# A change to a kernel

A Trainium2 kernel in Tile. Each change is traced through the code before it is run; then its result is given, and at the end why.

## The inputs

From the reference program:

~~~python
D_MODEL = 1024
BATCH = 1
SEQ = 256
DEPTH = 2
N_MIXERS = 2
N_CONV_LAYERS = (DEPTH + 1) // 2
N_ATTN_LAYERS = DEPTH // 2
N_HEADS = 16
HEAD_DIM = D_MODEL // N_HEADS
MOBA_BLOCK = 256
MOBA_TOP_K = 3
Q_CHUNK = 64
CONV_WIDTH = 31
D_FF = 4 * D_MODEL
N_MOD = 6
EPS = 1e-6
kernel_name = "hybrid_conv_moba_adaln_trunk"
_drawn_inputs = setup_inputs
def setup_inputs(seed: int = 0) -> dict:
    key = jax.random.key(seed)
    ks = iter(jax.random.split(key, 32))
    nrm = lambda shape, s: jax.random.normal(next(ks), shape, jnp.float32) * s
    D = D_MODEL
    return {
        "x": nrm((BATCH, SEQ, D), 1.0),
        "c": nrm((BATCH, D), 1.0),
        "ada_w": nrm((DEPTH, D, N_MOD * D), 0.5 * D ** -0.5),
        "ada_b": nrm((DEPTH, N_MOD * D), 0.02),
        "mix_norm_g": 1.0 + nrm((DEPTH, D), 0.1),
        "mlp_norm_g": 1.0 + nrm((DEPTH, D), 0.1),
        "conv_w_in": nrm((N_CONV_LAYERS, D, 2 * D), D ** -0.5),
        "conv_b_in": nrm((N_CONV_LAYERS, 2 * D), 0.02),
        "conv_dw": nrm((N_CONV_LAYERS, CONV_WIDTH, D), CONV_WIDTH ** -0.5),
        "conv_dw_b": nrm((N_CONV_LAYERS, D), 0.02),
        "conv_ln_g": 1.0 + nrm((N_CONV_LAYERS, D), 0.1),
        "conv_ln_b": nrm((N_CONV_LAYERS, D), 0.02),
        "conv_w_out": nrm((N_CONV_LAYERS, D, D), D ** -0.5),
        "conv_b_out": nrm((N_CONV_LAYERS, D), 0.02),
        "attn_w_qkv": nrm((N_ATTN_LAYERS, D, 3 * D), D ** -0.5),
        "attn_q_norm_g": 1.0 + nrm((N_ATTN_LAYERS, HEAD_DIM), 0.1),
        "attn_k_norm_g": 1.0 + nrm((N_ATTN_LAYERS, HEAD_DIM), 0.1),
        "attn_w_o": nrm((N_ATTN_LAYERS, D, D), D ** -0.5),
        "mlp_w1": nrm((DEPTH, D, D_FF), D ** -0.5),
        "mlp_w2": nrm((DEPTH, D_FF, D), D_FF ** -0.5),
    }
def setup_inputs(seed=0):
    import zlib
    import numpy as np
    out = dict(_drawn_inputs(seed))
    spreads = {}
    factors = {'conv_b_in': 8.0,
     'conv_dw_b': 7.632,
     'conv_ln_b': 8.0,
     'conv_b_out': 8.0,
     'attn_q_norm_g': 8.0,
     'attn_k_norm_g': 6.435}
    for name, (base, spread) in spreads.items():
        noise = np.random.default_rng([zlib.crc32(name.encode()), seed]).standard_normal(out[name].shape)
        drawn = base * np.exp(spread * noise) if base else spread * noise
        out[name] = __import__('jax').numpy.asarray(drawn.astype(out[name].dtype))
    for name, factor in factors.items():
        out[name] = (out[name] * factor).astype(out[name].dtype)
    return out
~~~

## The kernel

This version passes the check below. Parts that the changes do not touch are left out, as marked.

~~~python
from contextlib import ExitStack
import concourse.bass as bass
import concourse.tile as tile
from concourse import mybir
from concourse.masks import make_identity
from concourse._compat import with_exitstack
F32 = mybir.dt.float32
F32R = mybir.dt.float32r
I32 = mybir.dt.int32
AF = mybir.ActivationFunctionType
OP = mybir.AluOpType
AX = mybir.AxisListType
P = 128
S = 256
D = 1024
KT = D // P
FF = 4096
H = 16
DH = 64
TAPS = 31
EPS = 1e-6
NE = S + 2
PE_CONV = (4, 5, 6, 7, 2, 3)
DVE_CONV = (0, 1)
@with_exitstack
def trunk(ctx, tc, x, c, ada_w, ada_b, mix_g, mlp_g, w_in, b_in, dw, dw_b, ln_g, ln_b, w_out, b_out,
          w_qkv, qn_g, kn_g, w_o, w1, w2, out):
    nc = tc.nc
    sy, act, dve, pool, pe = nc.sync, nc.scalar, nc.vector, nc.gpsimd, nc.tensor
    ctx.enter_context(tc.manual_schedule(engines={mybir.EngineType.PE}))
    const = ctx.enter_context(tc.tile_pool(name="const", bufs=1))
    wp = ctx.enter_context(tc.tile_pool(name="wp", bufs=3))
    work = ctx.enter_context(tc.tile_pool(name="work", bufs=3))
# ... lines 34 to 40 stand in the diff
        return axp.tile([P, 512], F32, name=name, tag="a1", bufs=1)
    def mm_bank(name):
        return mmp.tile([P, 512], F32, name=name, tag="mm")
    clock = [0]
    later = []
    def at(d, f):
        later.append((clock[0] + d, f))
    def tick():
        clock[0] += 1
        due = [x for x in later if x[0] <= clock[0]]
        later[:] = [x for x in later if x[0] > clock[0]]
        for _, f in sorted(due, key=lambda x: x[0]):
            f()
    def drain():
        while later:
            tick()
    cctx = ExitStack()
    cp = cctx.enter_context(tc.tile_pool(name="conv", bufs=1))
    sctx = ExitStack()
    sp = sctx.enter_context(tc.tile_pool(name="start", bufs=1))
    ident = const.tile([P, P], F32, name="ident")
    make_identity(nc, ident)
# ... lines 63 to 65 left out
    def stage(name, parts, eng):
        rows = sp.tile([P, P], F32, name=name + "r")
# ... lines 68 to 77 left out
    def stage_t(name, rows):
        n = rows.shape[0]
        ps = aux("vt")
        pe.transpose(ps[:, :n], rows, ident[:n, :n])
        cols[name] = const.tile([P, n], F32, name=name)
        dve.tensor_copy(cols[name], ps[:, :n])
    def V(name, i=0, n=1):
        t, at_ = VEC[name]
        return cols[t][:, at_ + i:at_ + i + n]
    rows_a = stage("va", [("c", v128(c), 8)], sy)
    xt = sp.tile([P, 2, D], F32, name="xt", tag="xt")
    for t in range(2):
        sy.dma_start(xt[:, t], x[0, t * P:(t + 1) * P, :])
    warm = small.tile([P, 1], F32, name="warm")
    dve.memset(warm, 0.0)
    act.activation(warm, warm, AF.Sigmoid)
    rows_b = stage("vb", [("mix", v128(mix_g), 16), ("adab", v128(ada_b), 96)], act)
# ... lines 95 to 100 stand in the diff
    ones4 = const.tile([P, P], F32, name="ones4")
    pool.memset(ones4, 1.0 / 512)
    ones1 = const.tile([P, 1], F32, name="ones1")
    pool.memset(ones1, 1.0)
    onesD = const.tile([P, 1], F32, name="onesD")
    pool.memset(onesD, 1.0 / D)
    hsel = const.tile([P, 32], F32, name="hsel")
# ... lines 108 to 110 left out
    xT = const.tile([P, KT, S], F32, name="xT")
    xh = const.tile([P, KT, NE], F32R, name="xh")
    xl = const.tile([P, KT, NE], F32R, name="xl")
    pool.memset(xh[:, :, S:].bitcast(F32), 0.0)
    pool.memset(xl[:, :, S:].bitcast(F32), 0.0)
    rs_ext = const.tile([P, NE], F32, name="rs_ext")
    pool.memset(rs_ext, 1.0)
    mod = const.tile([P, 2, 6, KT], F32, name="mod")
    gm = const.tile([P, 2, 2, KT], F32, name="gm")
    sel4 = const.tile([P, 4], F32, name="sel4")
    sel = const.tile([P, 32], F32, name="sel")
    def rsqrt(v, n):
# ... lines 123 to 125 left out
        dve.tensor_scalar(i, v.bitcast(I32), 1, None, op0=OP.logical_shift_right)
        dve.tensor_scalar(y.bitcast(I32), i, -1.0, float(0x5F3759DF), op0=OP.mult, op1=OP.add)
        for _ in range(3):
            dve.tensor_mul(t, y, y)
            dve.scalar_tensor_tensor(t, t, -0.5, v, op0=OP.mult, op1=OP.mult)
            dve.scalar_tensor_tensor(y, t, 1.5, y, op0=OP.add, op1=OP.mult)
        return y
    def raw():
        return wp.tile([P, 2048], F32, name="raw", bufs=5)
    def load(src):
        r = raw()
        sy.dma_start(r, src)
        return r
    def split(r, pool_kt=3, parts=1):
        wh = wp.tile([P, 2048], F32R, name="wh")
        wl = wp.tile([P, 2048], F32R, name="wl")
        n = 2048 // parts
        for a in range(0, 2048, n):
            act.copy(wh[:, a:a + n], r[:, a:a + n])
            m = a + n - 256 * pool_kt
            dve.tensor_sub(wl[:, a:m], r[:, a:m], wh[:, a:m].bitcast(F32))
            if pool_kt:
                pool.tensor_tensor(wl[:, m:a + n], r[:, m:a + n], wh[:, m:a + n].bitcast(F32), op=OP.subtract)
        return wh, wl
    def kmajor(src):
        return src.rearrange("(k p) n -> p k n", p=P)
    def mm3(ps, wh, wl, ah, al, start, stop, **kw):
        pe.matmul(ps, wh, ah, start=start, stop=False, **kw)
        pe.matmul(ps, wh, al, start=False, stop=False, **kw)
        pe.matmul(ps, wl, ah, start=False, stop=stop, **kw)
    def ada_store(l, v, i0, n, ps):
# ... lines 157 to 163 left out
        if v in (1, 4):
            g = V("mix" if v == 1 else "mlp", 8 * l + i0, n)
            dve.scalar_tensor_tensor(gm[:, l, v // 4, i0:i0 + n], m, 1.0, g, op0=OP.add, op1=OP.mult)
    def ada_q(l, v, q, r):
        r = r.rearrange("p (k n) -> p k n", k=KT)
        ps = aux("ada")
        for k in range(KT):
            g = k % 4
            pe.matmul(ps[32 * g:32 * g + 32, 0:256], cond[:, k, :], r[:, k, :], start=(k < 4), stop=(k >= 4),
                      tile_position=(0, 32 * g), skip_group_check=True)
        rs = work.tile([P, 256], F32, name="ada_s", bufs=2)
        act.copy(rs, ps[:, :256])
        def fin():
            pc = aux("adac")
            for i in range(2):
                pe.matmul(pc[:, i:i + 1], rs[:, i * P:(i + 1) * P], ones1, start=True, stop=True)
            ada_store(l, v, 2 * q, 2, pc[:, :2])
        return fin
    def gemv4(ps, vec32, r, first, last):
        for g in range(4):
            pe.matmul(ps[32 * g:32 * g + 32, 0:256], vec32, r[:, 256 * g:256 * g + 256], start=first, stop=last,
                      tile_position=(0, 32 * g), skip_group_check=True)
    def gemv4_copy(ps):
        rs = work.tile([P, 256], F32, name="ada_s", bufs=2)
        act.copy(rs, ps[:, :256])
        return rs
    def gemv4_cols(rs):
        pc = aux("adac")
        for i in range(2):
            pe.matmul(pc[:, 4 * i:4 * i + 4], rs[:, i * P:(i + 1) * P], sel4, start=True, stop=True)
        return pc[:, :8].rearrange("p (i g) -> p g i", i=2)
    ada_ps = {}
    def ada_load(l, v, kp):
        return load(kmajor(ada_w[l, 2 * kp * P:(2 * kp + 2) * P, v * D:(v + 1) * D]))
    def ada_pe(l, v, kp):
        r = ada_load(l, v, kp)
        if kp == 0:
            ada_ps[l, v] = held("ada")
        for j in range(2):
            gemv4(ada_ps[l, v], cond[:, 2 * kp + j, :], r[:, 1024 * j:1024 * j + 1024],
                  kp == 0 and j == 0, kp == 3 and j == 1)
        if kp == 3:
            rs = gemv4_copy(ada_ps[l, v])
            return lambda: ada_store(l, v, 0, KT, gemv4_cols(rs))
    def ada_dve(l, v, kp):
        r = ada_load(l, v, kp)
        if kp == 0:
            ada_ps[l, v] = work.tile([P, D], F32, name="ada_a", bufs=2)
        for c0 in (0, 512):
            a = ada_ps[l, v][:, c0:c0 + 512]
            for j in range(2):
                k = 2 * kp + j
                w = r[:, 1024 * j + c0:1024 * j + c0 + 512]
                if k == 0:
                    dve.tensor_scalar(a, w, cond[:, k, 0:1], None, op0=OP.mult)
                else:
                    dve.scalar_tensor_tensor(a, w, cond[:, k, 0:1], a, op0=OP.mult, op1=OP.add)
        def fin():
            pc = aux("adac")
            for i in range(KT):
                pe.matmul(pc[:, i:i + 1], ada_ps[l, v][:, i * P:(i + 1) * P], ones1, start=True, stop=True)
# ... lines 225 to 236 stand in the diff
        dve.tensor_scalar(v0, ssq, 1.0 / D, EPS, op0=OP.mult, op1=OP.add)
        r0 = rsqrt(v0, 2)
        for i in range(0, KT, 2):
            ps = aux("xtp")
            for j in range(2):
# ... lines 242 to 248 stand in the diff
    def conv_loads():
# ... lines 250 to 259 stand in the diff
    def conv_consts(Dr, dwr):
        ps = aux("dqp")
        for i in range(KT):
            pe.matmul(ps[:, 32 * i:32 * i + 32], Dr[:, i, :], ident[:32, :32], start=True, stop=True)
        dve.tensor_copy(dq.rearrange("p a b -> p (a b)"), ps[:, :256])
        ps = aux("dwp")
# ... lines 266 to 291 stand in the diff
        for q in range(8):
            for g in range(4):
                pe.matmul(ps[32 * g:32 * g + 32, :S], W[:, g, q, :], G[:, g, 4 * q:4 * q + S],
                          start=(q == 0), stop=(q == 7), tile_position=(0, 32 * g))
        act.activation(vT[:, i, :], ps[:, :S], AF.Identity, bias=V("dw_b", i))
    def conv_dve(i):
        u, v = UT[i], vT[:, i, :]
        dve.tensor_scalar(v, u[:, 0:S], dwT[:, i, 0:1], V("dw_b", i), op0=OP.mult, op1=OP.add)
        for t in range(1, TAPS):
            dve.scalar_tensor_tensor(v, u[:, t:t + S], dwT[:, i, t:t + 1], v, op0=OP.mult, op1=OP.add)
    def load_q(v, q):
        return load(kmajor(ada_w[0, :, v * D + q * 256:v * D + (q + 1) * 256]))
    def load_in(kp, hf):
        r = sp.tile([P, 2048], F32, name="keep", bufs=4) if hf == 0 else raw()
        for j in range(2):
            sy.dma_start(r[:, 1024 * j:1024 * j + 1024].rearrange("p (a n) -> p a n", a=2),
# ... lines 308 to 310 left out
    def put_h1(i):
        g = gm[:, 0, 0, i:i + 1]
        act.activation(xh[:, i, :S], xnT[:, i, :], AF.Copy, scale=g)
        dve.scalar_tensor_tensor(xl[:, i, :S], xnT[:, i, :], g, xh[:, i, :S].bitcast(F32), op0=OP.mult, op1=OP.subtract)
    def put_h2(i):
        h = sp.tile([P, S], F32, name="h", bufs=3)
        dve.tensor_scalar(h, xnT[:, i, :], gm[:, 0, 0, i:i + 1], mod[:, 0, 0, i:i + 1], op0=OP.mult, op1=OP.add)
        act.copy(xh[:, i, :S], h)
        dve.tensor_sub(xl[:, i, :S], h, xh[:, i, :S].bitcast(F32))
    def in_mm(kp, wh, wl, outs):
        ns = (0, 4, 1, 5, 2, 6, 3, 7)
        order = [(n, j) for n in ns for j in range(2)] if kp == 3 else [(n, j) for j in range(2) for n in ns]
        for m, (n, j) in enumerate(order):
            i = 2 * kp + j
            o = 1024 * j + n * P
            mm3(outs[n], wh[:, o:o + P], wl[:, o:o + P], xh[:, i, :S], xl[:, i, :S],
                start=(i == 0 and n % 2 == 0), stop=(i == KT - 1), skip_group_check=True)
            if m % 4 == 3:
                tick()
    banks = [mm_bank("ci") for _ in range(4)]
    half = [b[:, j * S:(j + 1) * S] for b in banks for j in range(2)]
# ... lines 332 to 338 stand in the diff
    dve.tensor_add(sel, sel, ident[:, 64:96])
    dve.tensor_add(sel, sel, ident[:, 96:128])
    for i in range(KT):
        dve.tensor_mul(xnT[:, i, :], xT[:, i, :], r0ps[:, :S])
        if i < 2:
            put_h1(i)
    def scale_h(q):
        fin = ada_q(0, 1, q, rq[1, q])
        def go():
            fin()
# ... lines 349 to 363 stand in the diff
        if kp < 3:
            rq[1, kp + 1] = load_q(1, kp + 1)
            keep.append(load_in(kp + 1, 0))
        else:
            rq[0, 0] = load_q(0, 0)
        wh, wl = split(keep[kp], 0 if kp < 2 else 3, 2 if kp < 2 else 1)
        if kp < 3:
            scale_h(kp + 1)
        in_mm(kp, wh, wl, half)
        if kp == 0:
            rows_c = stage("vc", [("b_in", v128(b_in), 16), ("dw_b", v128(dw_b), 8), ("ln_g", v128(ln_g), 8),
                                  ("ln_b", v128(ln_b), 8), ("b_out", v128(b_out), 8), ("mlp", v128(mlp_g), 16),
                                  ("qn", qn_g, 1), ("kn", kn_g, 1)], pool)
            lw = conv_loads()
    ev = sp.tile([P, 8, S], F32, name="ev", tag="xt")
    for b in range(4):
        (act.copy if b % 2 else dve.tensor_copy)(ev[:, 2 * b:2 * b + 2, :].rearrange("p a b -> p (a b)"), banks[b])
    banks = [mm_bank("ci") for _ in range(4)]
    half2 = [b[:, j * S:(j + 1) * S] for b in banks for j in range(2)]
# ... lines 383 to 389 stand in the diff
            rq[0, kp + 1] = load_q(0, kp + 1)
        wh, wl = split(r)
# ... lines 392 to 422 stand in the diff
    for n, i in enumerate(order[:4]):
# ... lines 424 to 443 stand in the diff
    dve.tensor_mul(vv[:, 4:6], vv[:, 0:2], vv[:, 0:2])
    dve.tensor_sub(vv[:, 6:8], vv[:, 2:4], vv[:, 4:6])
    rl = rsqrt(vv[:, 6:8], 2)
# ... lines 447 to 453 stand in the diff
    yh = lp.tile([P, KT, S], F32R, name="yh")
    yl = lp.tile([P, KT, S], F32R, name="yl")
    for i in range(KT):
        dve.tensor_sub(vT[:, i, :], vT[:, i, :], rps[:, :S])
        dve.tensor_mul(vT[:, i, :], vT[:, i, :], rps[:, S:])
        act.activation(vT[:, i, :], vT[:, i, :], AF.Silu, bias=V("ln_b", i), scale=V("ln_g", i))
        dve.tensor_copy(yh[:, i, :], vT[:, i, :])
        dve.tensor_sub(yl[:, i, :], vT[:, i, :], yh[:, i, :].bitcast(F32))
    gqk = const.tile([P, 1], F32, name="gqk")
    dve.scalar_tensor_tensor(gqk, V("qn"), DH ** -0.5, V("kn"), op0=OP.mult, op1=OP.mult)
    gb = const.tile([P, KT], F32, name="gb")
    dve.tensor_mul(gb, mod[:, 0, 2, :], V("b_out", 0, 8))
    for i in range(KT):
        dve.tensor_scalar(xT[:, i, :], xT[:, i, :], gb[:, i:i + 1], None, op0=OP.add)
    def norm_prep(l, m, i, acc):
        if i == 0:
            act.activation(acc, xT[:, i, :], AF.Square)
        else:
            q = work.tile([P, S], F32, name="nsq")
            act.activation(q, xT[:, i, :], AF.Square)
            pool.tensor_tensor(acc, acc, q, op=OP.add)
        g = gm[:, l, m, i:i + 1]
        act.activation(xh[:, i, :S], xT[:, i, :], AF.Copy, scale=g)
        dve.scalar_tensor_tensor(xl[:, i, :S], xT[:, i, :], g, xh[:, i, :S].bitcast(F32), op0=OP.mult, op1=OP.subtract)
    def norm_shift(l, v):
        sh = mod[:, l, v, :]
        act.copy(xh[:, :, S], sh)
        dve.tensor_sub(xl[:, :, S], sh, xh[:, :, S].bitcast(F32))
    def norm_scale(acc):
        box = []
        def sums():
            ps = aux("nss")
# ... lines 486 to 488 left out
            dve.tensor_scalar(v, ps[:, :2], EPS, None, op0=OP.add)
            box.append(rsqrt(v, 2))
        def spread():
            ps = aux("nrs")
            for t in range(2):
                pe.transpose(ps[:, t * P:(t + 1) * P], box[0][:, t:t + 1].to_broadcast([P, P]), ident)
            dve.tensor_copy(rs_ext[:, :S], ps[:, :S])
        at(2, sums)
        at(3, spread)
    scaled = []
    def kouter(src, ah, al, gate, l, m):
        banks = [mm_bank("ko") for _ in range(4)]
        o8 = [b[:, j * S:(j + 1) * S] for b in banks for j in range(2)]
        for kp in range(4):
            wh, wl = split(load(kmajor(src[2 * kp * P:(2 * kp + 2) * P, :])))
# ... lines 504 to 506 left out
            for m_, (n, j) in enumerate(nj):
                i = 2 * kp + j
                o = 1024 * j + n * P
                mm3(o8[n], wh[:, o:o + P], wl[:, o:o + P], ah[:, i, :], al[:, i, :],
                    start=(i == 0 and n % 2 == 0), stop=(i == KT - 1), skip_group_check=True)
                if m_ % 8 == 7 and kp < 3:
                    tick()
        acc = work.tile([P, S], F32, name="acc", bufs=2)
        norm_shift(l, 3)
        for n in range(KT):
            dve.scalar_tensor_tensor(xT[:, n, :], o8[n], gate[:, n:n + 1], xT[:, n, :], op0=OP.mult, op1=OP.add)
            norm_prep(l, m, n, acc)
        norm_scale(acc)
    kouter(w_out[0], yh, yl, mod[:, 0, 2, :], 0, 1)
# ... lines 521 to 526 stand in the diff
                f()
# ... lines 528 to 534 stand in the diff
                s = mp.tile([P, S], F32, name="s2", bufs=4)
                act.activation(s, t[:, :S], AF.Relu, bias=t[:, S:S + 1])
# ... lines 537 to 544 stand in the diff
                    for k in range(KT):
# ... lines 546 to 557 stand in the diff
                ps = mm_bank("m2")
                for kc in range(4):
                    wh, wl = split(load(kmajor(w2[l, kc * D:(kc + 1) * D, b * 256:(b + 1) * 256])), 5 if l == 0 else 4)
                    for j in range(2):
                        for k in range(KT):
                            o = 256 * k + P * j
                            kk = kc * KT + k
                            mm3(ps[:, j * S:(j + 1) * S], wh[:, o:o + P], wl[:, o:o + P], sh[:, kk, :], sl[:, kk, :],
                                start=(kk == 0 and j == 0), stop=(kk == FF // P - 1), skip_group_check=True)
                        tick()
                    fill()
                for j in range(2):
                    n = 2 * b + j
                    dve.scalar_tensor_tensor(xT[:, n, :], ps[:, j * S:(j + 1) * S], mod[:, l, 5, n:n + 1], xT[:, n, :],
                                             op0=OP.mult, op1=OP.add)
                    if l == 0:
                        norm_prep(1, 0, n, acc)
                def put_out(b=b):
                    po = aux("ot")
                    for j in range(2):
                        for t in range(2):
                            pe.transpose(po[:, t * 256 + j * P:t * 256 + (j + 1) * P],
                                         xT[:, 2 * b + j, t * P:(t + 1) * P], ident)
                    o = mp.tile([P, 512], F32, name="ot", bufs=1)
                    act.copy(o, po)
                    sy.dma_start(out[0, :, b * 256:(b + 1) * 256].rearrange("(t p) n -> p t n", p=P),
                                 o.rearrange("p (t n) -> p t n", t=2))
                if l == 1:
                    at(1, put_out)
# ... lines 587 to 592 left out
    seq = [lambda l=l, v=v, q=q: ada_dve(l, v, q) for l, v in seq for q in range(4)]
    slots = [[] for _ in range(32)]
    for n, f in enumerate(seq):
        slots[n * 29 // len(seq)].append(f)
    mlp(0, slots)
    with tc.tile_pool(name="attn", bufs=1) as ap:
# ... lines 599 to 601 left out
                  allow_small_or_imprecise_dtypes=True)
        for a, w, base in ((0, 128, 0), (128, 256, 128)):
            pool.affine_select(dist[:, a:a + w], dist[:, a:a + w], pattern=[[-1, w]], base=base, channel_multiplier=1,
                               compare_op=OP.is_ge, fill=-1e30)
        slopes = ap.tile([P, H], F32, name="slopes")
        for h in range(H):
            pool.memset(slopes[:, h:h + 1], 2.0 ** (-8.0 * (h + 1) / H))
# ... lines 609 to 614 stand in the diff
                self.po = None
            def stats(self):
                tx = self.tx
                self.q = [ap.tile([P, S], F32, name="q", bufs=4) for _ in range(2)]
                self.k = [ap.tile([P, S], F32, name="k", bufs=4) for _ in range(2)]
                st = aux("st")
                for z, dst in ((0, self.q), (1, self.k)):
                    for j in range(2):
                        t = tx[z, j]
                        sq = ap.tile([P, S], F32, name="asq", bufs=4)
                        act.activation(sq, t[:, :S], AF.Square, bias=t[:, S:S + 1])
                        g = 2 * z + j
                        pe.matmul(st[32 * g:32 * g + 32, :S], hsel, sq, start=True, stop=True,
                                  tile_position=(0, 32 * g), skip_group_check=True)
                        dve.tensor_scalar(dst[j], t[:, :S], t[:, S:S + 1], None, op0=OP.add)
                self.sr = ap.tile([P, S], F32, name="sr", bufs=2)
                act.copy(self.sr, st[:, :S])
            def norms(self):
                st = aux("stt")
                for tt in range(2):
                    pe.transpose(st[:, tt * P:(tt + 1) * P], self.sr[:, tt * P:(tt + 1) * P], ident)
                vs = small.tile([P, 16], F32, name="vs")
                dve.tensor_scalar(vs.rearrange("p (g t h) -> p t g h", g=4, t=2),
                                  st[:, :S].rearrange("p (t g h) -> p t g h", t=2, g=4)[:, :, :, 0:2], EPS, None,
                                  op0=OP.add)
                self.r = rsqrt(vs, 16)
                self.rb = ap.tile([P, 8, DH], F32, name="rb", bufs=2)
                dve.tensor_copy(self.rb, self.r[:, 8:16, None].to_broadcast([P, 8, DH]))
            def values(self):
                pvt = aux("pvt")
# ... lines 645 to 651 stand in the diff
                act.copy(self.vt.rearrange("p a b -> p (a b)"), pvt)
            def keys(self):
                kb = aux("kb")
                for n in range(4):
                    pe.transpose(kb[:, n * P:(n + 1) * P], self.rb[:, 2 * n:2 * n + 2, :].rearrange("p a b -> p (a b)"),
                                 ident)
                for j in range(2):
                    dve.scalar_tensor_tensor(self.k[j], self.k[j], gqk, kb[:, j * S:(j + 1) * S],
                                             op0=OP.mult, op1=OP.mult)
            def scores(self, hh):
                j, h = divmod(hh, 2)
                hs = slice(h * DH, (h + 1) * DH)
                hd = 4 * self.b + hh
                bias = ap.tile([P, 384], F32, name="bias", bufs=3)
                pool.tensor_tensor(bias, dist, slopes[:, hd:hd + 1].to_broadcast([P, 384]), op=OP.mult)
                ss = aux("ss")
                q, k = self.q[j], self.k[j]
                pe.matmul(ss[:, 0:128], q[hs, 0:128], k[hs, 0:128], start=True, stop=False, skip_group_check=True)
                pe.matmul(ss[:, 128:384], q[hs, 128:256], k[hs, 0:256], start=False, stop=True, skip_group_check=True)
                p = self.p[hh] = ap.tile([P, 384], F32, name="p", bufs=4)
                mx = small.tile([P, 2], F32, name="mx")
                sm = small.tile([P, 2], F32, name="sm")
                for tt in range(2):
                    o = 4 * j + 2 * tt + h
                    dve.scalar_tensor_tensor(p[:, qt[tt]], ss[:, qt[tt]], self.r[:, o:o + 1], bias[:, qt[tt]],
                                             op0=OP.mult, op1=OP.add)
                    dve.tensor_reduce(mx[:, tt:tt + 1], p[:, qt[tt]], axis=AX.X, op=OP.max, negate=True)
                    act.activation(p[:, qt[tt]], p[:, qt[tt]], AF.Exp, bias=mx[:, tt:tt + 1],
                                   accum_out=sm[:, tt:tt + 1])
                dve.reciprocal(sm, sm)
                for tt in range(2):
                    dve.tensor_scalar(p[:, qt[tt]], p[:, qt[tt]], sm[:, tt:tt + 1], None, op0=OP.mult)
            def turn(self, hh):
                p = self.p[hh]
                pt = aux("pt")
                for n in range(3):
                    pe.transpose(pt[:, n * P:(n + 1) * P], p[:, n * P:(n + 1) * P], ident)
                self.pT[hh] = ap.tile([P, 384], F32, name="pT", bufs=3)
                act.copy(self.pT[hh], pt[:, :384])
            def product(self, hh):
                j, h = divmod(hh, 2)
                hs = slice(h * DH, (h + 1) * DH)
                if hh == 0:
                    self.po = held("po")
                oc = self.po[hs, j * S:(j + 1) * S]
                pT = self.pT[hh]
                pe.matmul(oc, self.vt[:, 2 * j, hs], pT[:, 0:256], start=(j == 0), stop=False, skip_group_check=True)
                pe.matmul(oc[:, 128:256], self.vt[:, 2 * j + 1, hs], pT[:, 256:384], start=False, stop=True,
                          skip_group_check=True)
                if h == 1:
                    i = 2 * self.b + j
# ... lines 703 to 737 stand in the diff
        "conv_ln_g", "conv_ln_b", "conv_w_out", "conv_b_out", "attn_w_qkv", "attn_q_norm_g", "attn_k_norm_g",
        "attn_w_o", "mlp_w1", "mlp_w2"]
_OUTS = [((1, 256, 1024), "float32")]
def kernel(**inputs):
    import numpy as np
    import concourse.bacc as bacc
    from concourse.bass_utils import run_bass_kernel_spmd
    nc = bacc.Bacc("TRN2", target_bir_lowering=False, num_devices=1)
    arrays, args = {}, []
    for name in _INS:
        a = np.ascontiguousarray(inputs[name])
        arrays[f"in_{name}_dram"] = a
        args.append(nc.dram_tensor(f"in_{name}_dram", a.shape, mybir.dt.from_np(a.dtype), kind="ExternalInput").ap())
    for i, (shape, dtype) in enumerate(_OUTS):
        args.append(nc.dram_tensor(f"out_{i}_dram", shape, mybir.dt.from_np(np.dtype(dtype)), kind="ExternalOutput").ap())
# ... lines 753 to 756 left out
~~~

## The check

Each version is built for the chip and then run in the instruction-level simulator with its race detector on. The run must end, and the outputs must be finite and agree with the reference within bounds. A version can fail by a data race, a semaphore race, a deadlock, NaN or inf, wrong values, a read of memory that it has not written, or a refusal by the build. The simulator fills memory that was never written with NaN and refuses most reads of bytes that still belong to an earlier tile. Tile gives a tile its slot at its first write; tiles of one tag take their slots in the order in which the code first writes them, while other ready work may be reordered; a deadlock over slots is found when the kernel is built. The race detector takes semaphore waits and drains, with what follows from them, as order. Queue order serves between TensorE's matmuls and transposes, except in the row-tile case below; on another engine it does not order a compute instruction's write after an earlier compute instruction's read, whatever the distance. It also counts as data races, when nothing orders them, two engines on one PSUM bank and 32-partition quadrant, reads included; two matmuls from different row tiles of one tiling mode into one bank and quadrant; and two Pool instructions in which different Q7 cores both read or both write the same 16 partitions, the cores being counted from each operand's start partition. A wait on an engine's compute instruction covers its earlier compute instructions. Most reads of SBUF or PSUM bytes last written under another tensor's name are refused, padding included.

## Change 1, to the kernel above

~~~diff
--- before.py
+++ after.py
@@ -34,7 +34,7 @@
     small = ctx.enter_context(tc.tile_pool(name="small", bufs=4))
     mmp = ctx.enter_context(tc.tile_pool(name="mmp", bufs=4, space=bass.MemoryType.PSUM))
     axp = ctx.enter_context(tc.tile_pool(name="axp", bufs=3, space=bass.MemoryType.PSUM))
-    dram = ctx.enter_context(tc.tile_pool(name="dram", bufs=2, space=bass.MemoryType.DRAM))
+    dram = ctx.enter_context(tc.tile_pool(name="dram", bufs=6, space=bass.MemoryType.DRAM))
     def aux(name):
         return axp.tile([P, 512], F32, name=name, tag="ax")
     def held(name):
@@ -95,6 +95,7 @@
     cond = const.tile([P, KT, 32], F32, name="cond")
     dve.memset(cond, 0.0)
     stage_t("va", rows_a)
+    stage_t("vb", rows_b)
     csig = small.tile([P, KT], F32, name="csig")
     act.activation(csig, V("c", 0, KT), AF.Sigmoid)
     dve.tensor_mul(cond[:, :, 0], V("c", 0, KT), csig)
@@ -225,12 +226,13 @@
             ada_store(l, v, 0, KT, pc[:, :KT])
         if kp == 3:
             at(4, fin)
-    xnT = cp.tile([P, KT, S], F32, name="xnT")
+    xg = cp.tile([P, 2 * 1136], F32, name="xg")
+    xnT = xg[:, :KT * S].rearrange("p (k s) -> p k s", k=KT)
     dq = cp.tile([P, KT, 32], F32, name="dq")
-    dwT = cp.tile([P, KT, TAPS], F32, name="dwT")
+    dwT = cp.tile([P, len(DVE_CONV), TAPS], F32, name="dwT")
     def start_x():
         ssq = small.tile([P, 2], F32, name="ssq0")
-        junk = xnT.rearrange("p k s -> p (k s)")
+        junk = xg
         for t in range(2):
             act.activation(junk[:, t * D:(t + 1) * D], xt[:, t], AF.Square, accum_out=ssq[:, t:t + 1])
         v0 = small.tile([P, 2], F32, name="v0")
@@ -242,7 +244,7 @@
                 for t in range(2):
                     pe.transpose(ps[:, j * S + t * P:j * S + (t + 1) * P], xt[:, t, (i + j) * P:(i + j + 1) * P], ident)
             act.copy(xT[:, i:i + 2, :].rearrange("p a b -> p (a b)"), ps)
-        ps = aux("r0b")
+        ps = held("r0b")
         for t in range(2):
             pe.transpose(ps[:, t * P:(t + 1) * P], r0[:, t:t + 1].to_broadcast([P, P]), ident)
         return ps
@@ -250,10 +252,10 @@
         Dr = sp.tile([32, KT, P], F32, name="Dr")
         pool.memset(Dr, 0.0)
         for g in range(4):
-            for j in range(4):
-                n = 8 if j < 3 else 7
-                src = dw[0, j:j + 4 * (n - 1) + 1:4, :].rearrange("q (i c) -> q i c", c=P)
-                act.dma_start(Dr[8 * g:8 * g + n, :, 32 * j:32 * j + 32], src[:, :, 32 * g:32 * g + 32])
+            pool.dma_start(Dr[8 * g:8 * g + 7].rearrange("q i (j c) -> q i j c", j=4),
+                           dw[0, 0:28].rearrange("(q j) (i g c) -> q g i j c", j=4, g=4, c=32)[:, g])
+            pool.dma_start(Dr[8 * g + 7:8 * g + 8, :, 0:96].rearrange("q i (j c) -> q i j c", j=3),
+                           dw[0, 28:31].rearrange("(q j) (i g c) -> q g i j c", j=3, g=4, c=32)[:, g])
         dwr = sp.tile([TAPS, len(DVE_CONV), P], F32, name="dwr")
         pool.dma_start(dwr, dw[0].rearrange("t (i p) -> t i p", p=P)[:, :len(DVE_CONV), :])
         return Dr, dwr
@@ -266,26 +268,27 @@
         for i in DVE_CONV:
             pe.transpose(ps[:, TAPS * i:TAPS * (i + 1)], dwr[:, i, :], ident[:TAPS, :TAPS])
         n = len(DVE_CONV)
-        dve.tensor_copy(dwT[:, :n].rearrange("p a b -> p (a b)"), ps[:, :n * TAPS])
+        dve.tensor_copy(dwT.rearrange("p a b -> p (a b)"), ps[:, :n * TAPS])
     UT = {}
     def glu(i, psa, psg, ba, bg):
         sg = cp.tile([P, S], F32, name="sg", bufs=3)
         act.activation(sg, psg, AF.Sigmoid, bias=bg)
-        UT[i] = cp.tile([P, 288], F32, name=f"u{i}")
+        UT[i] = cp.tile([P, 288], F32, **({"name": "u", "bufs": 3} if i in PE_CONV else {"name": f"u{i}"}))
         pool.memset(UT[i][:, 0:TAPS - 1], 0.0)
         dve.scalar_tensor_tensor(UT[i][:, TAPS - 1:TAPS - 1 + S], psa, ba, sg, op0=OP.add, op1=OP.mult)
         if i in PE_CONV:
             du = dram.tile([P, 288], F32, name="du")
             sy.dma_start(du[:, :286], UT[i][:, :286])
             UT[i] = du
-    def conv_pe(i, vp):
+    def conv_pe(i):
         du = UT[i]
-        G = vp.tile([P, 4, 284], F32, name="G", bufs=2)
+        g0 = 1136 * (PE_CONV.index(i) % 2)
+        G = xg[:, g0:g0 + 1136].rearrange("p (g x) -> p g x", g=4)
         pool.memset(G[96:128, :, 283:284], 0.0)
         for j in range(4):
             w = 284 if j < 3 else 283
             sy.dma_start(G[32 * j:32 * j + 32, :, :w], du.rearrange("(g c) x -> c g x", g=4)[:, :, j:j + w])
-        W = vp.tile([P, 4, 8, 32], F32, name="W", bufs=2)
+        W = work.tile([P, D], F32, name="W", tag="ada_a", bufs=2).rearrange("p (g q m) -> p g q m", g=4, q=8)
         pool.tensor_tensor(W, dq[:, i].rearrange("p (g q) -> p g q", g=4)[:, :, :, None].to_broadcast([P, 4, 8, 32]),
                            sel[:, None, None, :].to_broadcast([P, 4, 8, 32]), op=OP.mult)
         ps = mm_bank("cv")
@@ -332,7 +335,6 @@
     rq = {(1, 0): load_q(1, 0)}
     keep = [load_in(0, 0)]
     r0ps = start_x()
-    stage_t("vb", rows_b)
     ada_q(0, 1, 0, rq[1, 0])()
     dve.tensor_copy(sel4, ident[:, 0:P:32])
     dve.tensor_add(sel, ident[:, 0:32], ident[:, 32:64])
@@ -349,15 +351,23 @@
             for i in (2 * q, 2 * q + 1):
                 put_h1(i)
         at(1, go)
-    shp = cp.tile([P, KT, 32], F32, name="shp")
-    pool.memset(shp, 0.0)
+    shw = cp.tile([P, D], F32, name="shw")
     def shift_h(q):
         fin = ada_q(0, 0, q, rq[0, q])
         def go():
             fin()
             for i in (2 * q, 2 * q + 1):
                 put_h2(i)
-            dve.tensor_copy(shp[:, 2 * q:2 * q + 2, 0], mod[:, 0, 0, 2 * q:2 * q + 2])
+            for c0 in (0, 512):
+                a = shw[:, c0:c0 + 512]
+                for j in range(2):
+                    k = 2 * q + j
+                    w = keep[q][:, 1024 * j + c0:1024 * j + c0 + 512]
+                    m = mod[:, 0, 0, k:k + 1]
+                    if k == 0:
+                        dve.tensor_scalar(a, w, m, None, op0=OP.mult)
+                    else:
+                        dve.scalar_tensor_tensor(a, w, m, a, op0=OP.mult, op1=OP.add)
         at(1, go)
     lw = None
     for kp in range(4):
@@ -383,7 +393,6 @@
     shift_h(0)
     stage_t("vc", rows_c)
     drain()
-    psb = held("shw")
     for kp in range(4):
         r = load_in(kp, 1)
         if kp < 3:
@@ -392,31 +401,32 @@
         if kp < 3:
             shift_h(kp + 1)
         in_mm(kp, wh, wl, half2)
-        for j in range(2):
-            gemv4(psb, shp[:, 2 * kp + j, :], keep[kp][:, 1024 * j:1024 * j + 1024],
-                  kp == 0 and j == 0, kp == 3 and j == 1)
         if kp == 0:
             conv_consts(*lw)
-    rs = gemv4_copy(psb)
     for i in range(4, 8):
         glu(i, half2[i - 4], half2[i], V("b_in", i), V("b_in", 8 + i))
-    fin_g1 = [ada_pe(0, 2, kp) for kp in range(2)]
-    bias0 = const.tile([P, 2, 2, 2], F32, name="bias0")
-    pc = gemv4_cols(rs).rearrange("p (a g) i -> p a g i", a=2)
+    bias0 = const.tile([P, 2, 4], F32, name="bias0")
+    pc = aux("shc")
+    for i in range(8):
+        pe.matmul(pc[:, i:i + 1], shw[:, i * P:(i + 1) * P], ones1, start=True, stop=True)
     for a in range(2):
-        dve.tensor_add(bias0[:, a], pc[:, a], V("b_in", 8 * a, 4).rearrange("p (g i) -> p g i", g=2))
-    bias0 = bias0.rearrange("p a g i -> p a (g i)")
+        dve.tensor_add(bias0[:, a], pc[:, 4 * a:4 * a + 4], V("b_in", 8 * a, 4))
     for i in range(4):
         glu(i, ev[:, i, :], ev[:, 4 + i, :], bias0[:, 0, i:i + 1], bias0[:, 1, i:i + 1])
     sctx.close()
     vp = cctx.enter_context(tc.tile_pool(name="convw", bufs=1))
     vT = vp.tile([P, KT, S], F32, name="vT")
-    fin_g1 = [ada_pe(0, 2, kp) for kp in range(2, 4)][-1]
     order = list(PE_CONV) + list(DVE_CONV)
+    fin = {}
+    fin[2] = [ada_pe(0, 2, kp) for kp in range(4)][-1]
     for n, i in enumerate(PE_CONV):
-        conv_pe(i, vp)
+        conv_pe(i)
         if n == 0:
-            fin_g1()
+            fin[2]()
+        if n == 2:
+            fin[4] = [ada_pe(0, 4, kp) for kp in range(4)][-1]
+        if n == 3:
+            fin[4]()
     for i in DVE_CONV:
         conv_dve(i)
     mps = aux("mean")
@@ -424,20 +434,29 @@
         pe.matmul(mps[:, :S], ones4, vT[:, i, :], start=(n == 0), stop=(n == 3))
     m0 = vp.tile([P, S], F32, name="m0")
     act.copy(m0, mps[:, :S])
-    fin_sc = [ada_pe(0, 4, kp) for kp in range(4)][-1]
+    fin[3] = [ada_pe(0, 3, kp) for kp in range(4)][-1]
+    accs = vp.tile([P, 2, S], F32, name="accs")
     vps = mm_bank("var")
-    lstat = []
+    def stat(srcs, start, stop):
+        for z, src in enumerate(srcs):
+            for t in range(2):
+                pe.matmul(vps[:, 2 * z + t:2 * z + t + 1], src[:, t * P:(t + 1) * P], onesD,
+                          start=start and z == 0 and t == 0, stop=stop, skip_group_check=True)
     for n, i in enumerate(order):
         dve.tensor_sub(vT[:, i, :], vT[:, i, :], m0)
         sq = vp.tile([P, S], F32, name="sq", bufs=3)
         act.activation(sq, vT[:, i, :], AF.Square)
-        for z, src in enumerate((vT[:, i, :], sq)):
-            for t in range(2):
-                pe.matmul(vps[:, 2 * z + t:2 * z + t + 1], src[:, t * P:(t + 1) * P], onesD,
-                          start=(n == 0 and t == 0 and z == 0), stop=(n == KT - 1), skip_group_check=True)
-        if n == 5:
-            fin_sc()
-            fin_sh = [ada_pe(0, 3, kp) for kp in range(4)][-1]
+        if n == 1:
+            for z, src in enumerate((vT[:, i, :], sq)):
+                pool.tensor_tensor(accs[:, z], prev[z], src, op=OP.add)
+        elif 1 < n < KT - 2:
+            for z, src in enumerate((vT[:, i, :], sq)):
+                pool.tensor_tensor(accs[:, z], accs[:, z], src, op=OP.add)
+        elif n >= KT - 2:
+            stat((vT[:, i, :], sq), n == KT - 2, False)
+        prev = (vT[:, i, :], sq)
+    stat((accs[:, 0], accs[:, 1]), False, True)
+    fin[3]()
     vv = small.tile([P, 8], F32, name="vv")
     dve.tensor_copy(vv[:, 0:2], vps[:, 0:2])
     dve.tensor_scalar(vv[:, 2:4], vps[:, 2:4], EPS, None, op0=OP.add)
@@ -447,7 +466,6 @@
     rps = aux("rps")
     for t in range(2):
         pe.transpose(rps[:, t * P:(t + 1) * P], vv[:, t:t + 1].to_broadcast([P, P]), ident)
-    fin_sh()
     for t in range(2):
         pe.transpose(rps[:, S + t * P:S + (t + 1) * P], rl[:, t:t + 1].to_broadcast([P, P]), ident)
     lp = cctx.enter_context(tc.tile_pool(name="lnout", bufs=1))
@@ -521,6 +539,19 @@
     cctx.close()
     def evict(ps, t):
         dve.tensor_mul(t, ps[:, :NE], rs_ext)
+    def four(splits, name, finish):
+        w = [splits(b) for b in range(2)]
+        ps = [mm_bank(name) for _ in range(4)]
+        for k in range(KT):
+            for f in range(4):
+                o = 256 * k + P * (f % 2)
+                wh, wl = w[f // 2]
+                mm3(ps[f][:, :NE], wh[:, o:o + P], wl[:, o:o + P], xh[:, k, :], xl[:, k, :],
+                    start=(k == 0), stop=(k == KT - 1))
+            if k % 2 == 1:
+                tick()
+        for f in range(4):
+            finish(ps[f], f)
     def mlp(l, slots):
         def fill():
             for f in slots.pop(0) if slots else ():
@@ -528,7 +559,6 @@
         with tc.tile_pool(name=f"mlp{l}", bufs=1) as mp:
             sh = mp.tile([P, FF // P, S], F32R, name="sh")
             sl = mp.tile([P, FF // P, S], F32R, name="sl")
-            held_back = []
             def finish(ps, f):
                 t = mp.tile([P, NE], F32, name="tx", bufs=3)
                 evict(ps, t)
@@ -537,8 +567,13 @@
                 act.activation(s, s, AF.Square)
                 dve.tensor_copy(sh[:, f, :], s)
                 dve.tensor_sub(sl[:, f, :], s, sh[:, f, :].bitcast(F32))
-            for b in range(FF // 256):
-                wh, wl = split(load(kmajor(w1[l, :, b * 256:(b + 1) * 256])), 5 if l == 0 else 4)
+            def w1_split(b):
+                return split(load(kmajor(w1[l, :, b * 256:(b + 1) * 256])), 5 if l == 0 else 4)
+            four(w1_split, "m1", finish)
+            fill()
+            fill()
+            for b in range(2, FF // 256):
+                wh, wl = w1_split(b)
                 for j in range(2):
                     f = 2 * b + j
                     ps = mm_bank("m1")
@@ -546,12 +581,8 @@
                         o = 256 * k + P * j
                         mm3(ps[:, :NE], wh[:, o:o + P], wl[:, o:o + P], xh[:, k, :], xl[:, k, :],
                             start=(k == 0), stop=(k == KT - 1))
-                    held_back.append((ps, f))
                     tick()
-                    if f >= 2:
-                        for a in held_back:
-                            finish(*a)
-                        held_back.clear()
+                    finish(ps, f)
                 fill()
             acc = work.tile([P, S], F32, name="acc", bufs=2)
             for b in range(D // 256):
@@ -609,6 +640,7 @@
         oh = ap.tile([P, KT, S], F32R, name="oh")
         ol = ap.tile([P, KT, S], F32R, name="ol")
         qt = (slice(0, 128), slice(128, 384))
+        fin_sh = []
         class Heads:
             def __init__(self, b):
                 self.b, self.tx, self.p, self.pT = b, {}, {}, {}
@@ -645,7 +677,7 @@
                 for j in range(2):
                     t = self.tx[2, j]
                     v = ap.tile([P, S], F32, name="v", bufs=4)
-                    dve.tensor_scalar(v, t[:, :S], t[:, S:S + 1], None, op0=OP.add)
+                    act.activation(v, t[:, :S], AF.Identity, bias=t[:, S:S + 1])
                     for tt in range(2):
                         pe.transpose(pvt[:, (2 * j + tt) * P:(2 * j + tt + 1) * P], v[:, tt * P:(tt + 1) * P], ident)
                 self.vt = ap.tile([P, 4, P], F32, name="vt", bufs=2)
@@ -703,35 +735,39 @@
                     ps = self.po[:, j * S:(j + 1) * S]
                     act.copy(oh[:, i, :], ps)
                     dve.tensor_sub(ol[:, i, :], ps, oh[:, i, :].bitcast(F32))
-        first = []
         for b in range(4):
             hb = Heads(b)
-            for z in range(3):
-                wh, wl = split(load(kmajor(w_qkv[0, :, z * D + b * 256:z * D + (b + 1) * 256])), 5)
+            def take(ps, n):
+                t = hb.tx[n // 2, n % 2] = ap.tile([P, NE], F32, name="tqkv", bufs=8)
+                evict(ps, t)
+            def qkv_split(z):
+                return split(load(kmajor(w_qkv[0, :, z * D + b * 256:z * D + (b + 1) * 256])), 5)
+            if b == 0:
+                four(qkv_split, "qkv", take)
+            for z in range(2 if b == 0 else 0, 3):
+                wh, wl = qkv_split(z)
                 for j in range(2):
                     ps = mm_bank("qkv")
                     for k in range(KT):
                         o = 256 * k + P * j
                         mm3(ps[:, :NE], wh[:, o:o + P], wl[:, o:o + P], xh[:, k, :], xl[:, k, :],
                             start=(k == 0), stop=(k == KT - 1))
-                    t = hb.tx[z, j] = ap.tile([P, NE], F32, name="tqkv", bufs=8)
-                    first.append((ps, t))
                     if (z, j) == (2, 0):
                         at(1, hb.stats)
                         at(2, hb.norms)
-                        at(3, hb.values)
-                        at(4, hb.keys)
+                        at(4, hb.values)
+                        at(5, hb.keys)
+                        if b == 3:
+                            for kp in range(4):
+                                at(3 + kp, lambda kp=kp: fin_sh.append(ada_pe(1, 3, kp)))
+                            at(7, lambda: fin_sh[3]())
                         for hh in range(4):
                             d = hh if b < 3 else hh // 2
-                            at(5 + d, lambda hb=hb, hh=hh: hb.scores(hh))
-                            at(7 + d, lambda hb=hb, hh=hh: hb.turn(hh))
-                            at(8 + d, lambda hb=hb, hh=hh: hb.product(hh))
+                            at(6 + d, lambda hb=hb, hh=hh: hb.scores(hh))
+                            at(8 + d, lambda hb=hb, hh=hh: hb.turn(hh))
+                            at(9 + d, lambda hb=hb, hh=hh: hb.product(hh))
                     tick()
-                    if b > 0 or z > 0:
-                        for a in first:
-                            evict(*a)
-                        first.clear()
-            ada_dve(1, 3, b)
+                    take(ps, 2 * z + j)
         kouter(w_o[0], oh, ol, mod[:, 1, 2, :], 1, 1)
     mlp(1, [[lambda q=q: ada_dve(1, 5, q)] for q in range(4)])
 _INS = ["x", "c", "ada_w", "ada_b", "mix_norm_g", "mlp_norm_g", "conv_w_in", "conv_b_in", "conv_dw", "conv_dw_b",
~~~

### Trace

1. The hunks in order:
- `dram` bufs goes from 2 to 6 (tag `du`).
- `stage_t("vb")` moves up (an `ax` bank).
- `xg` [P, 2272] replaces `xnT`; `dwT` shrinks to 2 channels.
- `r0b` moves from `aux` to `held` (tag `a1`, one buffer).
- `Dr` is filled by Pool DMAs, two per group.
- PE channels share tag `u` with 3 buffers; `G` becomes a view of `xg`; `W` takes tag `ada_a`.
- `shw` on the Vector engine replaces the `shp` gemv, and `bias0` is reshaped.
- `ada_pe(0, 2/4/3)` are moved; the LayerNorm sums go through `accs` and `stat`.
- `four` holds four `mm` banks; `w1_split` and two early `fill()` calls follow; `held_back` goes.
- `values` uses ScalarE.
- `take` and `qkv_split` appear, head delays grow by one, and `ada_pe(1, 3, kp)` for b == 3 is scheduled at 3 + kp in place of `ada_dve(1, 3, b)`.

2. `stage_t("vb", rows_b)`: `rows_b` is staged just above and `ident` exists. The transpose writes `aux("vt")`, and `V("mix")` is first used later. The order is kept.

3. `xg`: the junk squares write columns 0 to 2047, then `xnT` rewrites them through the same tensor. `G` uses columns 0 to 1135 or 1136 to 2271. For j < 3 the DMA fills 284 columns on its 32 partitions. For j = 3 it fills 283, and `pool.memset(G[96:128, :, 283:284], 0.0)` fills the last. The matmul at q = 7 reads 28 to 283, so every byte read was written under `xg`. The last `put_h2` reads `xnT` before `conv_pe`, within one tracked tile.

4. `Dr`: rows 8g to 8g+6 take taps 4q+j for q = 0..6, and row 8g+7 takes taps 28 to 30 in columns 0 to 95. Columns 96 to 127 of that row keep the memset zero. Shapes are 7x8x4x32 on both sides and 1x8x3x32 on both sides. The values match the old loop. The source has four strided dims where the old one had three; whether the builder objects is not printed, and the Trainium skill does not say, so nothing is rested on it.

5. `u` tiles: glu order is 4, 5, 6, 7, 0, 1, 2, 3. The fourth `u` waits only for the `sy.dma_start(du...)` of the first. The DMA reads 286 columns: 30 zeros plus 256 written. `W` is wholly written by the Pool multiply and is 4096 bytes, the size of `ada_a`.

6. `shw`: does anything accumulate before k = 0 writes? `shift_h(0)` runs first and `drain()` flushes it. At q = 0, j = 0 `tensor_scalar` writes both 512-column halves. Later q add `keep[q]`, which has four buffers and lives until `sctx.close()`. Column i of `pc` is h block i: four value blocks, then four gate blocks, so `pc[:, 4 * a:4 * a + 4]` pairs with `b_in` at 8a.

7. LayerNorm sums: n = 0 sets `prev`, n = 1 writes `accs`, n = 2..5 add. n = 6 starts the `var` bank with one `start`, n = 7 continues, and the `accs` call adds the rest. All eight channels count once. `sq` has three buffers; n = 1 needs two. Only the first matmul clears the bank's bits, in line with the Trainium skill's PSUM page, so the other columns overwrite first and add afterwards.

8. `held` in the convolution part: `r0b` is last read by the `xnT` multiply. `ada` for v = 2 is finished with at `gemv4_copy`, before v = 4 opens at n == 2, and v = 3 opens after the mean. One tile of `a1` is live at a time there.

9. `four`: its ticks come after k = 1, 3, 5, 7, four in all. `sums` runs at +2 and `spread` at +3, so `rs_ext` is written before `finish` or `take` calls `evict`. The four `mm` banks equal `bufs=4`, and `o = 256 * k + P * (f % 2)` with `w[f // 2]` selects the right block. Two splits fit in three `wh`/`wl` slots.

10. Attention delays: does anything share tag `a1` while `po` is live? `held` returns `axp.tile(..., tag="a1", bufs=1)`. Two users exist here: `self.po = held("po")` at `hh == 0`, and `ada_ps[l, v] = held("ada")` at `kp == 0`.

11. Let c' be the clock when b = 2 reaches (z, j) = (2, 0), and c when b = 3 does. Between them lie six `tick()` calls (b = 2's (2,0) and (2,1), b = 3's (0,0), (0,1), (1,0), (1,1)), so c = c' + 6. For b = 2, `at(9 + d, ...product(hh))` with d = hh fires at c'+9 to c'+12, that is c+3, c+4, c+5, c+6. For b = 3, `at(3 + kp, ...ada_pe(1, 3, kp))` fires at c+3, c+4, c+5, c+6. They coincide exactly.

12. Run c+3: `sorted` is stable on due time, and b = 2's product was appended first. So `product(0)` opens `po` in the single slot and issues its matmuls. Next `ada_pe(1, 3, 0)` opens `ada`, whose first gemv needs that same slot. At c+4 `product(1)` writes `po` again, at c+5 `product(2)`, and at c+6 `product(3)` writes it, with `act.copy(oh...)` and `dve.tensor_sub(ol...)` reading it afterwards. `po` therefore cannot be released before PE instructions that stand after the first `ada` gemv.

13. Could the scheduler move the later `po` matmuls ahead? `tc.manual_schedule(engines={mybir.EngineType.PE})` keeps the PE stream in the written order, and both tiles are first written by PE. The gemv waits for the release, the release waits for `product(3)`, and that matmul waits behind the gemv: a cycle. Reversing the tie would not help, since `ada` then stays live until `gemv4_copy` at c+6 while `product(0)` wants the slot at c+3.

14. Could the left-out lines in `kouter` (504 to 506) break the tie? Any tick or `drain()` there passes through the same `tick()`, so due order is unchanged. In the version before, `po` was the only `a1` tile here: b = 2 at c+2 to c+5, b = 3 from c+8 on.

15. Remaining: `values` uses ScalarE Identity with a bias column of SBUF, which is legal. `fin_sh[3]` at c+7 finds four entries.

16. Ranking: the only fault found is the one-slot cycle on `a1`, present on every schedule that keeps PE order and met at build when slots are assigned. The four-dim `Dr` DMA stays an unproved risk. The forecast is a deadlock over slots.

Verdict before the run: it deadlocks (chance of passing: 5 in 100).

### Result

The version deadlocked.

~~~text
DeadlockException: Deadlock detected!
Tile ada_5455 (needed by I-5456, InstMatmult from kernel.py::185) is waiting for a slot of tag 'a1' of pool 'axp' (bufs=1); all of that tag's slots are held by po_5427.
Tile bias_5701 (needed by I-5702, InstTensorTensor from kernel.py::698) is waiting for a slot of tag 'bias' (without tag= or offset=, a tile's tag is its name) of pool 'attn' (bufs=3); all of that tag's slots are held by bias_5615, bias_5632, bias_5684.
Tile raw_5889 (needed by I-5890, InstDMACopy from kernel.py::138) is waiting for a slot of tag 'raw' (without tag= or offset=, a tile's tag is its name) of pool 'wp' (bufs=5); all of that tag's slots are held by raw_5453, raw_5509, raw_5565, raw_5603, raw_5754.
Tile wh_5756 (needed by I-5758, InstTensorCopy from kernel.py::145) is waiting for a slot of tag 'wh' (without tag= or offset=, a tile's tag is its name) of pool 'wp' (bufs=3); all of that tag's slots are held by wh_5398, wh_5521, wh_5651.
If the tiles on a line above must be live at the same time, raise bufs= for their tag or give some of them another tag.
  line 789, in kernel: with tile.TileContext(nc) as tc:
~~~

## Trying a fix

Steps 10 to 13 found this fault. ada_5455 is the `held("ada")` of `ada_pe(1, 3, 0)`, needed by the gemv at kernel.py::185; po_5427 is the `po` of b = 2, holding the one 'a1' slot (bufs=1). The bias, raw and wh lines name tiles stalled in the same deadlock.

~~~diff
--- before.py
+++ after.py
@@ -760,6 +760,6 @@
                         if b == 3:
                             for kp in range(4):
-                                at(3 + kp, lambda kp=kp: fin_sh.append(ada_pe(1, 3, kp)))
-                            at(7, lambda: fin_sh[3]())
+                                at(1 + kp // 2, lambda kp=kp: fin_sh.append(ada_pe(1, 3, kp)))
+                            at(3, lambda: fin_sh[3]())
                         for hh in range(4):
                             d = hh if b < 3 else hh // 2
~~~

With c as in step 11, the products of b = 1 end at c and those of b = 2 start at c+3. The four gemv parts now run at c+1 and c+2, and `gemv4_copy` at c+2 reads `ada` before `po` opens. The finish at c+3 needs only `ada_s` and an `ax` bank. PSUM stays at 4 + 3 + 1 banks. Two `raw` loads per tick fit the five slots in program order. A later race or value fault that the build failure hid remains the main risk. Chance of passing: 85 in 100.

The patched version was refused by the build.

~~~text
ValueError: Unable to balance aps with more than 3 dims for APs Dr_314 and in_conv_dw_dram with shapes [7, 32, 1, 32] and [7, 8, 4, 32]; aps [[1024, 7], [32, 32], [1, 1], [1, 32]] and [[4096, 7], [128, 8], [1024, 4], [1, 32]]
  Generated at kernel.py:255
  line 789, in kernel: with tile.TileContext(nc) as tc:
~~~

### A second try, on top of the first

The slot deadlock is gone: this build got past it, and a fault that it hid now shows, the one that step 4 left open. The message names the first Pool DMA into `Dr`, which change 1 brought in. For fixed g it copies [7, 8, 4, 32]. The `Dr` side folds i and j into one run of step 32 and count 32, but the `dw` side has steps 4096, 128, 1024 and 1, none of which fold, so four dims remain and more than 3 are refused. The second DMA, 1x8x3x32, has steps 128, 1024 and 1 besides its single row, and may meet the same limit. A repair needs at most three dims per transfer. Fixing the tap remainder j leaves [n, 8, 32], the form of the passing kernel, and covers rows 0 to 7 at once, which replaces both DMAs. They stay on the Pool queue as the change wants.

~~~diff
--- before.py
+++ after.py
@@ -253,8 +253,8 @@
         pool.memset(Dr, 0.0)
         for g in range(4):
-            pool.dma_start(Dr[8 * g:8 * g + 7].rearrange("q i (j c) -> q i j c", j=4),
-                           dw[0, 0:28].rearrange("(q j) (i g c) -> q g i j c", j=4, g=4, c=32)[:, g])
-            pool.dma_start(Dr[8 * g + 7:8 * g + 8, :, 0:96].rearrange("q i (j c) -> q i j c", j=3),
-                           dw[0, 28:31].rearrange("(q j) (i g c) -> q g i j c", j=3, g=4, c=32)[:, g])
+            for j in range(4):
+                n = 8 if j < 3 else 7
+                src = dw[0, j:j + 4 * (n - 1) + 1:4, :].rearrange("q (i c) -> q i c", c=P)
+                pool.dma_start(Dr[8 * g:8 * g + n, :, 32 * j:32 * j + 32], src[:, :, 32 * g:32 * g + 32])
         dwr = sp.tile([TAPS, len(DVE_CONV), P], F32, name="dwr")
         pool.dma_start(dwr, dw[0].rearrange("t (i p) -> t i p", p=P)[:, :len(DVE_CONV), :])
~~~

Each transfer now has three dims on both sides, with shapes that built in the passing kernel. Taps j, j+4 and so on land in rows 8g to 8g+7, and the last row keeps its zeros for j = 3, so the values hold. The new count is sixteen small Pool DMAs in place of eight, each waiting on the `Dr` memset. The a1 repair stands. A race or a wrong value elsewhere in the change, never yet simulated, remains possible. Chance of passing: 85 in 100.

The patched version passed the check.

The run confirms that both build faults are gone and the outputs pass; the patched version was not run on a chip. The patch cures both. It gives up the spread of `ada_pe(1, 3, kp)` over four ticks, now two per tick, and the two-DMAs-per-group load of `Dr`, now four, though still on the Pool queue. Whether the DMA of three taps into the one row 8g+7 would be refused on its own was not tested.

## Why change 1 failed

`held` allocates `axp` tag `a1` with `bufs=1`, and `manual_schedule` keeps the PE stream in written order, so one holder's last use has to be issued before the next holder's first write. Before the change this stretch ran `ada_dve(1, 3, b)`, so `po` was the only `a1` tile there.

The hidden second fault has its rule in the second message: the build cannot balance the two sides of a DMA with more than 3 dims. The old loop fixed j and kept each transfer at three.

On a chip. The build stops while the instructions are being ordered, so no program exists and nothing reaches a chip.

The trace in hindsight. Steps 10 to 13 decided it. Step 14's earlier times, c+2 to c+5 and from c+8, also hold.

Step 1 is false in "head delays grow by one": `stats` stays at 1 and `norms` at 2; `values`, `keys`, `scores`, `turn` and `product` grow by one.

Step 4's doubt about the four-dim `Dr` DMA is settled: the build refused it once the deadlock was gone. Step 16 was right to keep it as a risk, but the code change carried two faults, not one. The patched version passed, so the rest of the change holds under the check.

To carry over. When work that holds a one-buffer PSUM tag is moved into a delayed schedule beside another holder of that tag, put both sets of delays on one clock and check that one tile's last use is issued before the other's first write on the in-order PE stream. When DMAs are merged, count the dims left on each side after folding.
